# A change to a kernel

A Trainium2 kernel in raw Bass. Each change is traced through the code before it is run; then its result is given, and at the end why.

## The inputs

From the reference program:

~~~python
D_MODEL = 2048
BATCH = 1
SEQ = 256
DEPTH = 1
DEC_BATCH = 8
DEC_SEQ = 1
PAST_LEN = 2048
PAGE_SIZE = 128
CONV_WIDTH = D_MODEL // 2
RET_WIDTH = D_MODEL - CONV_WIDTH
RET_HEADS = 8
RET_HEAD_DIM = RET_WIDTH // RET_HEADS
CONV_K = 3
RET_CHUNK = 128
ROPE_BASE = 10000.0
IN_WIDTH = 3 * CONV_WIDTH + 4 * RET_WIDTH
PEER_HEADS = 8
PEER_NKEYS = 128
PEER_N = PEER_NKEYS * PEER_NKEYS
PEER_QDIM = 256
PEER_HALF = PEER_QDIM // 2
PEER_TOPK = 16
PEER_TOKEN_BLOCK = 128
EPS = 1e-6
GN_EPS = 1e-5
kernel_name = "hymba_conv_retention_peer_step"
_drawn_inputs = setup_inputs
def setup_inputs(seed: int = 0) -> dict:
    key = jax.random.key(seed)
    ks = jax.random.split(key, 16)
    f32 = jnp.float32
    nrm = lambda k, s, sc: jax.random.normal(k, s, f32) * sc
    return {
        'x_prompt': nrm(ks[0], (BATCH, SEQ, D_MODEL), 1.0),
        'x_sample': nrm(ks[1], (DEC_BATCH, DEC_SEQ, D_MODEL), 1.0),
        'state_conv': nrm(ks[2], (DEPTH, DEC_BATCH, CONV_K - 1, CONV_WIDTH), 1.0),
        'state_ret': nrm(ks[3], (DEPTH, DEC_BATCH, RET_HEADS, RET_HEAD_DIM, RET_HEAD_DIM), 1.0),
        'norm_mix_g': 1.0 + nrm(ks[4], (DEPTH, D_MODEL), 0.02),
        'w_in': nrm(ks[5], (DEPTH, D_MODEL, IN_WIDTH), D_MODEL ** -0.5),
        'conv_w': nrm(ks[6], (DEPTH, CONV_K, CONV_WIDTH), CONV_K ** -0.5),
        'ret_gn_g': 1.0 + nrm(ks[7], (DEPTH, RET_WIDTH), 0.02),
        'ret_gn_b': nrm(ks[8], (DEPTH, RET_WIDTH), 0.02),
        'w_out': nrm(ks[9], (DEPTH, D_MODEL, D_MODEL), D_MODEL ** -0.5),
        'norm_ffn_g': 1.0 + nrm(ks[10], (DEPTH, D_MODEL), 0.02),
        'peer_w_q': nrm(ks[11], (DEPTH, D_MODEL, PEER_HEADS * PEER_QDIM), D_MODEL ** -0.5),
        'peer_sub_keys': nrm(ks[12], (DEPTH, PEER_HEADS, 2, PEER_NKEYS, PEER_HALF), PEER_HALF ** -0.5),
        'peer_u': nrm(ks[13], (DEPTH, PEER_N, D_MODEL), D_MODEL ** -0.5),
        'peer_v': nrm(ks[14], (DEPTH, PEER_N, D_MODEL), PEER_HEADS ** -0.5),
        'norm_final_g': 1.0 + nrm(ks[15], (D_MODEL,), 0.02),
    }
def setup_inputs(seed=0):
    import zlib
    import numpy as np
    out = dict(_drawn_inputs(seed))
    spreads = {}
    factors = {'ret_gn_g': 11.877, 'ret_gn_b': 12.096, 'norm_final_g': 20.664, 'norm_ffn_g': 12.939}
    for name, (base, spread) in spreads.items():
        noise = np.random.default_rng([zlib.crc32(name.encode()), seed]).standard_normal(out[name].shape)
        drawn = base * np.exp(spread * noise) if base else spread * noise
        out[name] = __import__('jax').numpy.asarray(drawn.astype(out[name].dtype))
    for name, factor in factors.items():
        out[name] = (out[name] * factor).astype(out[name].dtype)
    return out
~~~

## The kernel

This version passes the check below. Parts that the changes do not touch are left out, as marked.

~~~python
from contextlib import ExitStack, contextmanager
import numpy as np
import concourse.bass as bass
from concourse import mybir
F32 = mybir.dt.float32
F32R = mybir.dt.float32r
U32 = mybir.dt.uint32
BF16 = mybir.dt.bfloat16
ALU = mybir.AluOpType
ACT = mybir.ActivationFunctionType
AX = mybir.AxisListType
P = 128
D = 2048
NPROMPT, NSAMPLE = 256, 8
T = NPROMPT + NSAMPLE
CH = D // P
HEADS = 8
HD = 128
PAST = 2048
NK, TOPK = 128, 16
SETS = 2 * HEADS
PICKS = HEADS * TOPK
EPS, GN_EPS = 1e-6, 1e-5
HALF = 8
HCOLS = HALF * P
# ... lines 26 to 31 stand in the diff
SPAN = 64
GB = 8
BATCHES = T // GB
STAGED = 3
BLOCKS = BATCHES // STAGED
QUAD = 4
QUADS = SPAN // QUAD
PARTS = 3
# ... lines 40 to 47 left out
W_MAIN = W_U0 + GROUP
TILES_ROUND = 2 * GROUP
# ... lines 50 to 87 left out
CHUNK_ORDER = [HEADS * part + h for h in range(HEADS) for part in (5, 4, 3, 6)] + \
              [HEADS * part + j for j in range(HEADS) for part in (2, 1, 0)]
CONSTS = {}
def layout_consts():
    at = 0
    for name, n in (("ones", P), ("ident", P), ("iota", P), ("cosq", T), ("sinq", T), ("cosk", T), ("sink", T),
                    ("decay", HEADS * P), ("xi", HEADS * P), ("zeta", HEADS), ("gchunk", HEADS),
                    ("gone", HEADS), ("diag", NSAMPLE), ("rows", 2 * TOPK)):
        CONSTS[name] = (at, n)
        at += n
    return at
NCONST = layout_consts()
KEEP = CONSTS["cosq"][0]
def shape_constants():
    f = np.float32
    c = np.zeros((P, NCONST), f)
    def put(name, v):
        at, n = CONSTS[name]
        c[:, at:at + n] = np.broadcast_to(np.asarray(v, f), (P, n))
    put("ones", 1.0)
# ... lines 108 to 129 left out
    at, n = CONSTS["diag"]
    c[0:STACK, at:at + n] = np.tile(np.eye(NSAMPLE), (STACK // NSAMPLE, 1))
    put("rows", ROW_STARTS + [0] + ROW_LENGTHS[:-1])
    return c
class Chain:
    def __init__(self, eng, sem):
        self.eng, self.sem, self.base, self.k = eng, sem, 0, 0
    def did(self, ins):
        ins.then_inc(self.sem, 1)
        self.k += 1
    def wait(self):
        self.eng.wait_ge(self.sem, self.base + self.k)
    @contextmanager
    def fori(self, lo, hi, per):
        base, k = self.base, self.k
        with self.eng.Fori(lo, hi) as i:
            self.base, self.k = base + k + (i - lo) * per, 0
            yield i
            assert self.k == per, f"{self.k} chained instructions in the loop's body, not {per}"
        self.base, self.k = base, k + (hi - lo) * per
def build(nc, halves, xT, conv_state, ret_state, norm_mix, conv_w, gn_g, gn_b, norm_ffn, keysT, norm_fin,
          consts, out_yT, out_conv, out_pret, out_sret):
    with ExitStack() as ctx:
        def sb(name, shape, dt=F32, scope=ctx):
            return scope.enter_context(nc.sbuf_tensor(name, shape, dt))
        def sem(name):
            return ctx.enter_context(nc.semaphore(name))
        raw = sb("raw", [P, RING, HALF, P])
        whi = sb("whi", [P, RING, HALF, P], F32R)
        wlo = sb("wlo", [P, RING, HALF, P], F32R)
        xhi = sb("xhi", [P, CH, T], F32R)
        xlo = sb("xlo", [P, CH, T], F32R)
        acc = sb("acc", [P, CH, T])
        keep = sb("keep", [P, KEEP])
        gains = sb("gains", [P, 3, CH])
        stats = sb("stats", [P, 3, T])
        meansq, rstd, newton = stats[:, 0], stats[:, 1], stats[:, 2]
        total = newton
        i1T = sb("i1T", [P, T, 2], BF16)
        i2T = sb("i2T", [P, T, 2], BF16)
        gate_parts = stats[:].rearrange("p a t -> p (a t)").bitcast(BF16)\
            .rearrange("p (n t d) -> p n t d", n=PARTS, d=2)
# ... lines 172 to 177 stand in the diff
        xglo = sb("xglo", [P, CH, T], F32R, mix)
        tables = sb("tables", [P, NCONST - KEEP], F32, mix)
        vT = sb("vT", [P, T], F32, mix)
        kT = sb("kT", [P, T], F32, mix)
        qT = sb("qT", [P, T], F32, mix)
        swapped = sb("swapped", [P, T], F32, mix)
        rot = sb("rot", [P, T], F32, mix)
        v_tok = sb("v_tok", [P, 2, P], F32, mix)
# ... lines 186 to 209 left out
        rx = sb("rx", [P, T], F32, mix)
        rx2 = sb("rx2", [P, T], F32, mix)
        squares = sb("squares", [P, SQ_RING, T], F32, mix)
# ... lines 213 to 227 left out
        def carver(region):
            at = [0]
            def carve(*shape):
                n = int(np.prod(shape))
                at[0] += n
                assert at[0] <= ROUTE
                names = " ".join("abcd"[:len(shape)])
                return region[:, at[0] - n:at[0]].rearrange(f"p ({names}) -> p {names}",
# ... lines 236 to 282 left out
        bank = [ctx.enter_context(nc.psum_tensor(f"bank{b}", [P, 512], F32)) for b in range(8)]
        ones, ident, iota = (keep[:, CONSTS[n][0]:sum(CONSTS[n])] for n in ("ones", "ident", "iota"))
# ... lines 285 to 295 left out
        warm_set = sem("warm_set")
# ... lines 297 to 304 left out
        sq_ready = sem("sq_ready")
        sq_used = sem("sq_used")
        sq_summed = sem("sq_summed")
        sum_done = sem("sum_done")
        ms_ready = sem("ms_ready")
        root_ready = sem("root_ready")
# ... lines 311 to 352 left out
        y_out = sem("y_out")
        stored = sem("stored")
# ... lines 355 to 386 left out
        def _(sp):
            def x_block(c):
                sp.dma_start(acc[:, 4 * c:4 * c + 4, :], xT[:, 4 * c:4 * c + 4, :]).then_inc(x_in[c], 16)
            def first_half(s):
                sp.dma_start(raw[:, s], halves[s]).then_inc(raw_full[s], 16)
            sp.dma_start(gains[:, 0, :], norm_mix).then_inc(gain_in, 16)
# ... lines 393 to 399 left out
            sp.dma_start(keep[:], consts[:, 0:KEEP]).then_inc(keep_in, 16)
            first_half(3)
            def fetch(n, at):
                for s in range(RING):
                    sp.wait_ge(lo_done, n + s - (RING - 1))
                    sp.dma_start(raw[:, s], halves[at + s]).then_inc(raw_full[s], 16)
            turns = 2 * GROUP // RING
            with sp.Fori(1, 2 * (C_LEAD + GROUP) // RING) as r:
                fetch(r * RING, r * RING)
            with sp.Fori(1, LEAD) as g:
                for i in range(turns):
                    fetch(2 * (C_LEAD + g * GROUP) + i * RING, 2 * u_tile(g) + i * RING)
            with sp.Fori(0, MIXED) as g:
                n = 2 * (C_MAIN + g * TILES_ROUND)
                for i in range(turns):
                    fetch(n + i * RING, 2 * u_tile(g + LEAD) + i * RING)
                for i in range(turns):
                    fetch(n + 2 * GROUP + i * RING, 2 * v_tile(g) + i * RING)
            with sp.Fori(MIXED, GROUPS - 1) as g:
                for i in range(turns):
                    fetch(2 * (C_TAIL + (g - MIXED) * GROUP) + i * RING, 2 * v_tile(g) + i * RING)
# ... lines 421 to 430 stand in the diff
        def _(pool):
            pool.wait_ge(x_in[3], 16)
            pool.dma_start(tables[:], consts[:, KEEP:NCONST]).then_inc(consts_in, 16)
            for i, g in ((1, norm_ffn), (2, norm_fin)):
                pool.dma_start(gains[:, i, :], g).then_inc(consts_in, 16)
            pool.dma_start(gn[:, 0, :], gn_g).then_inc(consts_in, 16)
            pool.dma_start(gn[:, 1, :], gn_b).then_inc(consts_in, 16)
            pool.dma_start(cw[:], conv_w).then_inc(consts_in, 16)
# ... lines 439 to 456 left out
            at, n = CONSTS["rows"]
            pool.dma_start(rows_sb.rearrange("p n a -> p (n a)"), consts[:, at:at + n]).then_inc(keys_in, 16)
# ... lines 459 to 479 left out
        def _(act):
            def hi_half(r, off):
                s = off % RING
                act.wait_ge(raw_full[s], 16 * (r + off // RING + 1))
                if not (isinstance(r, int) and RING * r + off < RING):
                    act.wait_ge(half_used, RING * r + off - (RING - 1))
                nc.scalar.copy(whi[:, s], raw[:, s]).then_inc(hi_done, 1)
            def ahead(r, k):
                hi_half(r, 2 * k + 2)
                hi_half(r, 2 * k + 3)
            def tile_done(r, k):
                act.wait_ge(half_used, RING * r + 2 * k + 2)
            def squares_of(c, n, src):
                if not (isinstance(n, int) and n < CH + 2):
                    act.wait_ge(sq_used, n - 1)
                nc.scalar.activation(pair[:, c % 2], src, ACT.Square).then_inc(sq_ready, 1)
# ... lines 496 to 501 stand in the diff
                nc.scalar.copy(swapped[0:64], bank[k][64:128, 0:T])
                nc.scalar.copy(swapped[64:128], bank[k][0:64, 0:T]).then_inc(swap_ready, 1)
# ... lines 504 to 510 stand in the diff
                if c % 4 == 0:
                    act.wait_ge(x_in[c // 4], 16)
                times_gains(0, c)
                if c == 3:
                    hi_half(0, 0)
                if c == 11:
                    hi_half(0, 1)
            def first_squares():
# ... lines 519 to 532 stand in the diff
                tiles, att, norm = steps_of(h)
                if first:
                    first_squares()
                elif loads_tiles(h):
                    ahead(r, 0)
                if att:
                    act.wait_ge(turned, h)
                    nc.scalar.copy(v_tok[:], bank[4][:, 0:2 * P].rearrange("p (c e) -> p c e", c=2))
                    nc.scalar.copy(vs_tok[:], bank[4][0:STACK, 2 * P:3 * P]).then_inc(tok_ready, 1)
                if norm:
                    root(h)
# ... lines 544 to 566 left out
                if att:
                    act.wait_ge(dev_ready, h)
                    nc.scalar.activation(gnorm[:], dev[:], ACT.Square).then_inc(dsq_ready, 1)
# ... lines 570 to 580 left out
            for c in range(CH):
                ahead(r0, c)
                act.wait_ge(x1_ready, c + 1)
                squares_of(c, CH + c, acc[:, c, :])
                times_gains(1, c)
            samp_sets = samp.rearrange("p h c k -> p (h c) k")
            def scores_out(j, b):
# ... lines 588 to 592 left out
                for t in range(2):
                    nc.scalar.activation(sc[:, b, t], bank[4 + b][:, t * NK:(t + 1) * NK], ACT.Identity,
                                         scale=r_tok[:, t:t + 1])
                nc.scalar.activation(samp_sets[0:NSAMPLE, bass.ds(j, 1)],
                                     bank[4 + b][0:NSAMPLE, 2 * NK:3 * NK].unsqueeze(1), ACT.Identity,
                                     scale=r_tok[0:NSAMPLE, 2:3]).then_inc(sc_ready, 1)
            r0 = W_Q // 2
            act.wait_ge(keys_in, 32)
            def query_tiles(i):
                for k in range(4):
# ... lines 603 to 609 stand in the diff
                    nc.scalar.copy(qs[:, k % 2], bank[k][:, 0:T]).then_inc(q_ready, 1)
                    if not (first and k == 0):
                        scores_out(i * 4 + k - 1, (k - 1) % 2)
                    act.wait_ge(x2_ready, i * 4 + k + 1)
                    nc.scalar.copy(xhi[:, bass.ds(i * 4 + k, 1), :], pair[:, k % 2].unsqueeze(1)).then_inc(x2h_ready, 1)
            query_tiles(0)
            with act.Fori(1, SETS // 4) as i:
                query_tiles(i)
            scores_out(SETS - 1, (SETS - 1) % 2)
            def gelu_out(r, k, g):
                tile_done(r, k)
                b = k % BANKS
                nc.scalar.activation(hid[:, slot_of(g, k)], bank[b][:, 0:T].unsqueeze(1), ACT.Gelu)\
# ... lines 623 to 678 left out
                v_round(g, (g - MIXED) % 2)
            load_root(2)
            r = C_TAIL // 2 + (GROUPS - 1 - MIXED) * (GROUP // 2)
            for c in range(CH):
                if c % 2 == 0 and c // 2 < GROUP - 1:
                    ahead(r, c // 2)
                act.wait_ge(bank_free[c % BANKS],
                            FREED_TAIL + (GROUPS - 1 - MIXED) * (CH // BANKS) + c // BANKS + 1)
# ... lines 687 to 693 stand in the diff
                s = off % RING
                pe.wait_ge(lo_done, RING * r + off + 1)
                for c in range(HALF):
                    for sem_, need in (waits[c] if c in waits else ()):
                        pe.wait_ge(sem_, need)
                    nc.tensor.matmul(out, whi[:, s, c], mh[c], start=start and c == 0, stop=False)
                    nc.tensor.matmul(out, whi[:, s, c], ml[c], start=False, stop=False)
                    mm = nc.tensor.matmul(out, wlo[:, s, c], mh[c], start=False, stop=stop and c == HALF - 1)
                mm.then_inc(half_used, 1)
            def out_free(o4, off):
                if o4 is None or isinstance(o4, int) and BANKS * o4 + off < BANKS:
                    return
                pe.wait_ge(bank_free[off % BANKS], o4 + off // BANKS)
            def tile(r, k, o4, off, hi_, lo_, waits=({}, {}), between=None):
                out_free(o4, off)
                b = bank[off % BANKS][:, 0:T]
                half(r, 2 * k, b, [hi_[:, c, :] for c in range(HALF)], [lo_[:, c, :] for c in range(HALF)],
                     True, False, waits[0])
                if between:
                    between()
                half(r, 2 * k + 1, b, [hi_[:, HALF + c, :] for c in range(HALF)],
                     [lo_[:, HALF + c, :] for c in range(HALF)], False, True, waits[1])
# ... lines 716 to 725 stand in the diff
            def stacked(parts):
                return parts[:].rearrange("p a b s -> p (a b s)").bitcast(F32)
            def turn(p):
                pe.wait_ge(bank_free[0], p + 1)
                pe.wait_ge(rot_ready, 2 * p + 2)
                for t in range(2):
                    nc.tensor.transpose(bank[4][:, t * P:(t + 1) * P], vT[:, t * P:(t + 1) * P], ident)
                pe.wait_ge(v_parts_ready, p + 1)
                nc.tensor.transpose(bank[4][0:STACK, 2 * P:3 * P], stacked(v_parts), ident)
                for t in range(2):
                    nc.tensor.transpose(bank[5][:, t * P:(t + 1) * P], kT[:, t * P:(t + 1) * P], ident)
                pe.wait_ge(k_parts_ready, p + 1)
                nc.tensor.transpose(bank[5][0:STACK, 2 * P:3 * P], stacked(k_parts), ident)
                for t in range(2):
                    mm = nc.tensor.matmul(bank[6][:, t * P:(t + 1) * P], kT[:, t * P:(t + 1) * P],
                                          qT[:, t * P:(t + 1) * P], start=True, stop=True)
                mm.then_inc(turned, 1)
            def states(p):
                if not (isinstance(p, int) and p == 0):
                    pe.wait_ge(ms_ready, p + 1)
                pe.wait_ge(tok_ready, p + 1)
                pe.wait_ge(att_ready, p + 1)
                for t in range(2):
                    nc.tensor.matmul(bank[7][:, t * P:(t + 1) * P], k_tok[:, t], v_tok[:, t], start=True, stop=True)
                for t in range(2):
                    mm = nc.tensor.matmul(bank[4 + t][:], ks_tok[:], v_diag[:, 4 * t:4 * t + 4, :],
                                          start=True, stop=True)
                mm.then_inc(st_done, 1)
            def outputs(p):
                pe.wait_ge(s1_ready, p + 1)
                nc.tensor.matmul(bank[6][:, 0:P], v_tok[:, 0], scored[:, 0], start=True, stop=True)
# ... lines 757 to 759 left out
                for b in range(NSAMPLE):
                    mm = nc.tensor.matmul(bank[6][:, NPROMPT + b:NPROMPT + b + 1], s_new[:, b],
                                          qT[:, NPROMPT + b:NPROMPT + b + 1], start=True, stop=True)
                mm.then_inc(o_done, 1)
            def mean(p):
                pe.wait_ge(o_ready, p + 1)
                nc.tensor.matmul(bank[7][:, 0:T], ones, oT[:], start=True, stop=True).then_inc(mean_done, 1)
            def variance(p):
                pe.wait_ge(dsq_ready, p + 1)
                nc.tensor.matmul(bank[7][:, 0:T], ones, gnorm[:], start=True, stop=True).then_inc(var_done, 1)
            def head(h):
                r, first = h * 2, isinstance(h, int) and h == 0
                tiles, att, _ = steps_of(h)
                for k, part in enumerate((turn, states, outputs, mean)):
                    if att:
                        part(h - 1)
# ... lines 776 to 789 left out
            def out_tiles(i):
                first = isinstance(i, int) and i == 0
                for k in range(4):
                    w = ({}, {})
                    if first and k == 0:
                        w = tuple({c: [(y_ready, y_turn(s * HALF + c) + 1)] for c in range(HALF)} for s in range(2))
# ... lines 796 to 801 left out
            def score(j, b):
# ... lines 803 to 805 left out
                for t, (t0, n) in enumerate(TOK):
                    mm = nc.tensor.matmul(bank[4 + b][0:n, t * NK:(t + 1) * NK], qs[:, b, t0:t0 + n],
                                          keys_sb[:, j, :], start=True, stop=True)
                mm.then_inc(sc_done, 1)
            def query_tiles(i):
                first = isinstance(i, int) and i == 0
                for k in range(4):
# ... lines 813 to 819 left out
                    half(r, 2 * k, b, [xghi[:, c, :] for c in range(HALF)], [xglo[:, c, :] for c in range(HALF)],
# ... lines 821 to 823 left out
                    else:
                        if first and k == 1:
                            pe.wait_ge(x2_ready, 1)
                            for t, (t0, n) in enumerate(TOK):
                                mm = nc.tensor.matmul(bank[7][0:n, t:t + 1], rstd[:, t0:t0 + n], ident[:, 0:1],
                                                      start=True, stop=True)
                            mm.then_inc(r_turned, 1)
                            pe.wait_ge(keys_in, 32)
                        score(i * 4 + k - 1, (k - 1) % 2)
                    half(r, 2 * k + 1, b, [xghi[:, HALF + c, :] for c in range(HALF)],
                         [xglo[:, HALF + c, :] for c in range(HALF)], False, True, w[1])
# ... lines 835 to 838 left out
            def batch(n, e):
# ... lines 840 to 842 left out
                for t in range(GB):
                    o = bank[4 + e][:, t * SPAN:(t + 1) * SPAN]
                    for part in range(PARTS):
                        mm = nc.tensor.matmul(o, onehot2[:, e, t], gated1[:, e, part, t],
                                              start=part == 0, stop=part == PARTS - 1)
                mm.then_inc(gb_used, 1)
            for k in range(GROUP):
                if k < BANKS:
                    pe.wait_ge(q_ready, SETS - BANKS + k + 1)
                    b = bank[k][:, 0:T]
                    for s in range(2):
                        w = {c: [(norm_ready, CH + s * HALF + c + 1)] for c in range(HALF)} if k == 0 else {}
                        half(C_LEAD // 2, 2 * k + s, b, [xhi[:, s * HALF + c, :] for c in range(HALF)],
                             [xlo[:, s * HALF + c, :] for c in range(HALF)], s == 0, s == 1, w)
# ... lines 857 to 866 left out
            for b, src in ((4, pick1), (5, pick2), (6, pgate)):
                for t, (t0, n) in enumerate(TOK):
                    flat = src[:, t].rearrange("p h k -> p (h k)")
                    mm = nc.tensor.transpose(bank[b][:, t0:t0 + n], flat[0:n], ident[0:n, 0:n])
            mm.then_inc(picks_turned, 1)
# ... lines 872 to 875 left out
            def v_tiles(r, k0, o4, off0, g, buf, hook):
                w_hi, w_lo = expanded(buf)
                for k in range(GROUP):
                    for s in range(2):
                        off = off0 + 2 * k + s
                        out_free(o4, off)
                        w = {0: [(w_ready, (g + 1) * GROUP)]} if k == 0 and s == 0 else {}
                        half(r, 2 * (k0 + k) + s, bank[off % BANKS][:, 0:T], [w_hi[:, c] for c in range(GROUP)],
# ... lines 884 to 897 left out
                        lambda k: None)
            for g in range(MIXED):
                rounds(g)
            for g in range(MIXED, GROUPS):
                v_round(g, (g - MIXED) % 2)
            sum_over_partitions(3)
        @block.vector
        def _(dve):
# ... lines 906 to 911 stand in the diff
                v.tensor_tensor(wlo[:, s], raw[:, s], whi[:, s].bitcast(F32), ALU.subtract).then_inc(lo_done, 1)
            def ahead(r, k):
                lo_half(r, 2 * k + 2)
                lo_half(r, 2 * k + 3)
            def tile_done(r, k):
                dve.wait_ge(half_used, RING * r + 2 * k + 2)
            def mean_square(scale, eps, src, need):
                for s_, n_ in need:
                    dve.wait_ge(s_, n_)
# ... lines 921 to 933 stand in the diff
                ins = v.scalar_tensor_tensor(out=xglo[:, c, :], in0=acc[:, c, :], scalar=gains[:, i, c:c + 1],
                                             in1=xghi[:, c, :].bitcast(F32), op0=ALU.mult, op1=ALU.subtract)
                if c % 2:
                    ins.then_inc(norm_ready, 1)
            for c in range(CH):
                times_gains_low(0, c)
                if c == 3:
                    lo_half(0, 0)
                if c == 11:
                    lo_half(0, 1)
            def add_square(c, n, of):
                dve.wait_ge(sq_ready, n + 1)
                if c == 0:
                    v.tensor_copy(total, of).then_inc(sq_used, 1)
                else:
# ... lines 949 to 963 stand in the diff
                ch.did(v.tensor_tensor(four, four, rx[:].unsqueeze(1).to_broadcast([P, 4, T]), ALU.mult))
                ch.wait()
            def rotate(dst, b, cos, sin, n):
                dve.wait_ge(swap_ready, n + 1)
                if not (isinstance(n, int) and n == 0):
                    dve.wait_ge(rot_ready, n)
                v.tensor_tensor(dst[:], bank[b][:, 0:T], table(cos), ALU.mult).then_inc(bank_free[b], 1)
                ch.did(v.tensor_tensor(rot[:], swapped[:], table(sin), ALU.mult))
                ch.wait()
                v.tensor_tensor(dst[:], dst[:], rot[:], ALU.add).then_inc(rot_ready, 1)
            def of_head(name, p, n=1):
                return table(name)[:, bass.ds(p * n, n)]
            def attention_in(p):
                dve.wait_ge(turned, p + 1)
                v.tensor_scalar(k_tok[:], bank[5][:, 0:2 * P].rearrange("p (c e) -> p c e", c=2),
                                of_head("zeta", p), None, ALU.mult)
                v.tensor_copy(ks_tok[:], bank[5][0:STACK, 2 * P:3 * P])
                v.tensor_tensor(scored[:], bank[6][:, 0:2 * P].rearrange("p (c e) -> p c e", c=2),
                                of_head("decay", p, P).unsqueeze(1).to_broadcast([P, 2, P]), ALU.mult)
                v.tensor_tensor(qx[:], qT[:, P:2 * P], of_head("xi", p, P), ALU.mult)
                dve.wait_ge(tok_ready, p + 1)
                v.tensor_tensor(v_diag[:], vs_tok[:].unsqueeze(1).to_broadcast([STACK, NSAMPLE, P]),
                                table("diag")[0:STACK].unsqueeze(2).to_broadcast([STACK, NSAMPLE, P]),
                                ALU.mult).then_inc(att_ready, 1)
            def new_states(p):
# ... lines 989 to 992 left out
                v.scalar_tensor_tensor(out=state2[:], in0=state1[:], scalar=of_head("gchunk", p),
                                       in1=bank[7][:, P:2 * P], op0=ALU.mult, op1=ALU.add)
                dve.wait_ge(s_in, (p + 1) * 16)
                for t in range(2):
                    last = v.scalar_tensor_tensor(
                        out=s_new[:, 4 * t:4 * t + 4, :], in0=s_old[:, 4 * t:4 * t + 4, :],
                        scalar=of_head("gone", p), in1=bank[4 + t][:].rearrange("p (b e) -> p b e", b=4),
                        op0=ALU.mult, op1=ALU.add)
                last.then_inc(snew_ready, 1)
            def deviation(p):
                dve.wait_ge(o_ready, p + 1)
                dve.wait_ge(mean_done, p + 1)
                v.scalar_tensor_tensor(out=dev[:], in0=bank[7][:, 0:T], scalar=-1.0 / HD, in1=oT[:],
                                       op0=ALU.mult, op1=ALU.add).then_inc(dev_ready, 1)
            def normed(p):
                reciprocal_root(p + 2)
                if not (isinstance(p, int) and p == 0):
                    dve.wait_ge(y_ready, y_turn(p) if isinstance(p, int) else p)
                ch.did(v.tensor_tensor(yv[:], dev[:], rstd, ALU.mult))
                ch.wait()
                ch.did(v.tensor_scalar(yv[:], yv[:], gn[:, 0, bass.ds(p, 1)], gn[:, 1, bass.ds(p, 1)],
                                       ALU.mult, ALU.add))
                ch.wait()
                dve.wait_ge(silu_done, p + 1)
                ch.did(v.tensor_tensor(yv[:], yv[:], silu[:], ALU.mult))
                split_y(p)
            def parts_of(x, hi, lo, ready):
                twice = x[:, NPROMPT:T].unsqueeze(1).to_broadcast([P, 2, NSAMPLE])
                ch.did(v.tensor_copy(hi, twice))
                ch.wait()
                v.tensor_tensor(lo, twice, hi.bitcast(F32), ALU.subtract).then_inc(ready, 1)
            def values_out(h):
                tile_done(h * 2, 0)
                v.tensor_tensor(vT[:], bank[0][:, 0:T], rx[:], ALU.mult).then_inc(bank_free[0], 1)
                dve.wait_ge(bank_free[0], h + 1)
                parts_of(vT, v_parts[:, :, 0], v_parts[:, :, 1], v_parts_ready)
            def gates_out(p):
                dve.wait_ge(half_used, RING * (p * 2) + 2 * BANKS)
                v.tensor_tensor(silu[:], bank[3][:, 0:T], rx[:], ALU.mult).then_inc(bank_free[3], 1)
            def head(h):
# ... lines 1033 to 1039 left out
                if norm:
                    mean_square(1.0 / HD, GN_EPS, bank[7][:, 0:T], [(var_done, h - 1)])
# ... lines 1042 to 1064 left out
                if tiles:
                    tile_done(r, 2)
                    rotate(qT, 2, "cosq", "sinq", h * 2 + 1)
                    if first:
                        ahead(r, 3)
                        ch.did(v.tensor_tensor(rx2[:], rx[:], rx[:], ALU.mult))
                if att:
                    deviation(h - 1)
            def split_y(c):
                ch.wait()
                ch.did(v.tensor_copy(xhi[:, bass.ds(c, 1), :], yv[:].unsqueeze(1)))
                ch.wait()
                v.tensor_tensor(xlo[:, bass.ds(c, 1), :], yv[:].unsqueeze(1),
# ... lines 1078 to 1084 stand in the diff
                    ahead(W_CONV // 2, k)
            def channel(c):
                r, o4, j = W_CONV // 2, W_CONV // BANKS, c
                sel = bass.ds(c, 1)
                conv_ahead(3 * j)
                dve.wait_ge(y_ready, y_turn(HEADS + c))
                ch.did(v.tensor_copy(us[:, 0:2, :], sconv[:, sel].rearrange("p c a b -> p (c a) b")))
                conv_ahead(3 * j + 1)
                bh, bc, bb = ((3 * j + n) % BANKS for n in range(3))
                tile_done(r, 3 * j)
                v.tensor_tensor(hcs[:], bank[bh][:, 0:T], rx2[:], ALU.mult).then_inc(bank_free[bh], 1)
                tile_done(r, 3 * j + 1)
                dve.wait_ge(bank_free[bh], o4 + (3 * j) // BANKS + 1)
                ch.did(v.tensor_tensor(us[:, 2, :], bank[bc][:, NPROMPT:T], hcs[:, NPROMPT:T], ALU.mult))
                v.tensor_tensor(up[:, 2:], bank[bc][:, 0:NPROMPT], hcs[:, 0:NPROMPT], ALU.mult)\
                    .then_inc(bank_free[bc], 1)
                dve.wait_ge(bank_free[bc], o4 + (3 * j + 1) // BANKS + 1)
                ch.wait()
# ... lines 1103 to 1106 left out
                v.tensor_scalar(yv[:, 0:NPROMPT], up[:, 0:NPROMPT], taps[0], None, ALU.mult)
                ch.did(v.tensor_scalar(yv[:, NPROMPT:], us[:, 0, :], taps[0], None, ALU.mult))
                for n in range(1, 3):
                    ch.wait()
                    v.scalar_tensor_tensor(out=yv[:, 0:NPROMPT], in0=up[:, n:n + NPROMPT], scalar=taps[n],
                                           in1=yv[:, 0:NPROMPT], op0=ALU.mult, op1=ALU.add)
                    ch.did(v.scalar_tensor_tensor(out=yv[:, NPROMPT:], in0=us[:, n, :], scalar=taps[n],
                                                  in1=yv[:, NPROMPT:], op0=ALU.mult, op1=ALU.add))
                conv_ahead(3 * j + 2)
                tile_done(r, 3 * j + 2)
                ch.wait()
                v.tensor_tensor(yv[:], yv[:], bank[bb][:, 0:T], ALU.mult).then_inc(bank_free[bb], 1)
                dve.wait_ge(bank_free[bb], o4 + (3 * j + 2) // BANKS + 1)
                ch.did(v.tensor_tensor(yv[:], yv[:], rx[:], ALU.mult))
# ... lines 1121 to 1124 left out
            mean_square(1.0 / HD, GN_EPS, bank[7][:, 0:T], [(var_done, HEADS)])
# ... lines 1126 to 1129 left out
            for c in range(CH):
                ahead(W_OUT // 2, c)
                tile_done(W_OUT // 2, c)
                v.tensor_tensor(acc[:, c, :], bank[c % BANKS][:, 0:T], acc[:, c, :], ALU.add).then_inc(x1_ready, 1)
                if c:
                    add_square(c - 1, CH + c - 1, pair[:, (c - 1) % 2])
                    times_gains_low(1, c - 1)
            add_square(CH - 1, 2 * CH - 1, pair[:, 1])
            times_gains_low(1, CH - 1)
            def x2_product(n, e):
# ... lines 1140 to 1142 left out
                v.scalar_tensor_tensor(out=pair[:, e:e + 1], in0=acc[:, c, :],
                                       scalar=gains[:, 1, c], in1=rstd.unsqueeze(1),
                                       op0=ALU.mult, op1=ALU.mult).then_inc(x2_ready, 1)
            def x2_low(n, e):
                dve.wait_ge(x2h_ready, n + 1)
                c = bass.ds(n, 1)
                v.tensor_tensor(xlo[:, c, :], pair[:, e:e + 1], xhi[:, c, :].bitcast(F32), ALU.subtract)\
                    .then_inc(norm_ready, 1)
            def hold():
                ch.wait()
# ... lines 1153 to 1180 left out
            def top_set(j, b, k, step=no_step):
# ... lines 1182 to 1184 left out
                ch.wait()
# ... lines 1186 to 1190 left out
                heads = bass.ds(i * 2, 2)
                for t in range(2):
                    b4 = best4[:, t].rearrange("p (h c) k -> p h c k", c=2)
                    i4 = idx4[:, t].rearrange("p (h c) k -> p h c k", c=2)
                    v.tensor_copy(sval[:, t, heads], b4)
                    last = v.tensor_copy(sidx[:, t, heads], i4)
                ch.did(last)
            def query_tiles(i):
                for k in range(4):
                    ahead(W_Q // 2 + i * 2, k)
                    if isinstance(i, int) and k == 0:
                        mean_square(1.0 / D, EPS, bank[7][:, 0:T], [(sum_done, 2)])
                        reciprocal_root(HEADS + 2)
                        x2_product(0, 0)
                        continue
                    x2_product(i * 4 + k, k % 2)
                    x2_low(i * 4 + k - 1, (k - 1) % 2)
                    if isinstance(i, int) and k == 1:
                        dve.wait_ge(r_turned, 1)
                        v.tensor_copy(r_tok[:, 0:2], bank[7][:, 0:2])
                        v.tensor_copy(r_tok[0:NSAMPLE, 2:3], bank[7][0:NSAMPLE, 2:3]).then_inc(r_tok_ready, 1)
                    top_set(i * 4 + k - 1, (k - 1) % 2, (k - 1) % 4)
                    if k == 0:
                        keep_sets(i - 1)
            query_tiles(0)
            with ch.fori(1, SETS // 4, 4 * 3 + 1) as i:
# ... lines 1217 to 1221 left out
            ch.wait()
            pace()
            def sums(out, lists, middle):
                first, second = lists
                at = 0
                for a0, na, nb in RECTS:
                    shape = middle + [na, nb]
                    k = len(middle)
                    place = (slice(None),) * k
                    o = out[place + (slice(at, at + na * nb),)]
                    o = o.rearrange("p (a b) -> p a b", a=na) if k == 1 else o.rearrange("p h (a b) -> p h a b", a=na)
                    last = v.tensor_tensor(o, first[place + (slice(a0, a0 + na),)].unsqueeze(k + 1).to_broadcast(shape),
                                           second[place + (slice(0, nb),)].unsqueeze(k).to_broadcast(shape), ALU.add)
                    at += na * nb
                return last
            def compare(n, m, with_, op):
                shape = [n, m * TOPK, TOPK // 2, 2]
                return v.tensor_tensor(marks[0:n, 0:m * TOPK * TOPK].rearrange("p (q a d) -> p q a d", a=TOPK // 2, d=2),
                                       twin[0:n, 0:m * TOPK].unsqueeze(2).to_broadcast(shape),
                                       with_[0:n].rearrange("p (a d) -> p a d", d=2).unsqueeze(1).to_broadcast(shape),
                                       op)
            def marked_sum(out, n, m, values, step):
                def view(x):
                    return x[0:n, 0:m * TOPK * TOPK].rearrange("p (m k a) -> p m k a", k=TOPK, a=TOPK)
                ch.did(v.tensor_tensor(view(marked), view(marks), values.to_broadcast([n, m, TOPK, TOPK]), ALU.mult))
                step()
                ch.wait()
                ch.did(v.tensor_reduce(out, view(marked), AX.X, ALU.add))
                ch.wait()
            def decode(n, m, places, ids1, ids2, out1, out2, step=no_step):
                def lists(x):
                    return x[0:n, 0:m * TOPK].rearrange("p (m a) -> p m a", a=TOPK)
                def pairs(x):
                    return x.rearrange("p m k -> p (m k)").unsqueeze(2).to_broadcast([n, m * TOPK, 2])
# ... lines 1256 to 1259 left out
                ch.wait()
                ch.did(compare(n, m, rows16[:, 0], ALU.is_ge))
                ch.wait()
                marked_sum(out1, n, m, lists(keys1).unsqueeze(2), step)
                marked_sum(row_of[0:n, 0:m], n, m, rows16[0:n, 1].unsqueeze(1).unsqueeze(1), step)
                step()
                ch.did(v.tensor_tensor(twin[0:n, 0:m * TOPK], pairs(places), pairs(row_of[0:n, 0:m]), ALU.subtract))
                ch.wait()
                ch.did(compare(n, m, iota16[:, 0:TOPK], ALU.is_equal))
                ch.wait()
                marked_sum(out2, n, m, lists(keys2).unsqueeze(2), step)
# ... lines 1271 to 1276 left out
            def route(h):
                sel = slice(h, h + 1)
                ch.wait()
                ch.did(v.tensor_copy(cand1.unsqueeze(2), cand[:, :, sel]))
# ... lines 1281 to 1283 left out
                ch.wait()
                v.tensor_copy(pickv[:, 0:2, sel], pval.unsqueeze(2))
                ch.did(v.tensor_copy(places[:, :, sel], ppos.unsqueeze(2)))
# ... lines 1287 to 1295 left out
            ch.wait()
# ... lines 1297 to 1302 left out
            ch.wait()
            ch.did(v.tensor_copy(pkplaces[0:n, 0], pkpos[0:n]))
            ch.wait()
# ... lines 1306 to 1312 left out
            ch.wait()
            dve.wait_ge(unpacked_in, 16 * HEADS)
            for n, t in ROWS:
                nt = t.stop - t.start
                last = v.tensor_tensor(pshift[0:n, t], pickv[0:n, t],
                                       pickv[0:n, t, :, 0:1].to_broadcast([n, nt, HEADS, TOPK]), ALU.subtract)
# ... lines 1319 to 1330 left out
            for n, t in ROWS:
                last = v.tensor_reduce(ptotal[0:n, t], pexp[0:n, t], AX.X, ALU.add)
            ch.did(last)
            ch.wait()
# ... lines 1335 to 1337 left out
            ch.wait()
            for n, t in ROWS:
                nt = t.stop - t.start
                last = v.tensor_tensor(pgate[0:n, t], pexp[0:n, t],
                                       precip[0:n, t].unsqueeze(3).to_broadcast([n, nt, HEADS, TOPK]), ALU.mult)
# ... lines 1343 to 1346 left out
            def twice(x):
                return x.unsqueeze(2).to_broadcast([P, T, 2])
# ... lines 1349 to 1351 left out
            ch.wait()
            ch.did(v.tensor_tensor(gate_rest[:, 0], bank[6][:, 0:T], gate_parts[:, 0, :, 0], ALU.subtract))
            ch.wait()
            ch.did(v.tensor_copy(gate_parts[:, 1], twice(gate_rest[:, 0])))
            ch.wait()
            ch.did(v.tensor_tensor(gate_parts[:, 2], twice(gate_rest[:, 0]), gate_parts[:, 1], ALU.subtract))
            ch.wait()
            def batch_in(n):
# ... lines 1360 to 1364 left out
                def equal(out, ids, picks, k):
                    shape = [P, GB, k // 2, 2]
                    return v.tensor_tensor(out.rearrange("p t (a d) -> p t a d", d=2),
                                           ids.rearrange("p (a d) -> p a d", d=2).unsqueeze(1).to_broadcast(shape),
                                           picks[:, tokens_of(b)].unsqueeze(2).to_broadcast(shape), ALU.is_equal)
                ch.did(equal(onehot1[:], iota16[:, half * SPAN:(half + 1) * SPAN], i1T, SPAN))
                equal(onehot2[:, e], iota16[:], i2T, P)
                ch.wait()
                shape = [P, GB, SPAN // 2, 2]
                for part in range(PARTS):
                    last = v.tensor_tensor(gated1[:, e, part].rearrange("p t (a d) -> p t a d", d=2),
                                           onehot1[:].rearrange("p t (a d) -> p t a d", d=2),
                                           gate_parts[:, part, tokens_of(b)].unsqueeze(2).to_broadcast(shape),
                                           ALU.mult)
# ... lines 1379 to 1388 left out
            def weigh(g, j, buf):
                if j < QUAD:
                    for k in (2 * j, 2 * j + 1):
# ... lines 1392 to 1397 left out
                        v.tensor_tensor(one, one, here[:, k // QUAD, :, k % QUAD], ALU.mult).then_inc(gt_ready, 1)
# ... lines 1399 to 1404 left out
            def add_out(r, k, off, j):
                dve.wait_ge(half_used, RING * r + 2 * k + j % 2 + 1)
                v.tensor_tensor(acc[:, j, :], bank[off % BANKS][:, 0:T], acc[:, j, :], ALU.add)\
                    .then_inc(bank_free[off % BANKS], 1)
# ... lines 1409 to 1441 left out
                rounds(g)
            for g in range(MIXED, GROUPS - 1):
                v_round(g, (g - MIXED) % 2)
            r = C_TAIL // 2 + (GROUPS - 1 - MIXED) * (GROUP // 2)
            for k in range(GROUP):
                if k < GROUP - 1:
                    ahead(r, k)
                for j in (2 * k, 2 * k + 1):
# ... lines 1450 to 1462 stand in the diff
    from concourse.bass_utils import run_bass_kernel_spmd
    a = np.asarray
    f = np.float32
    def tiles_of(w, order):
        n_in, n_out = w.shape
        return w.reshape(n_in // P, P, n_out // P, P)[order].transpose(2, 1, 0, 3)
    win = tiles_of(a(w_in)[0], np.arange(CH))
    wout = tiles_of(a(w_out)[0], np.r_[HEADS:2 * HEADS, 0:HEADS])
# ... lines 1471 to 1473 left out
    halves = np.empty((2 * TILES, P, HALF, P), f)
    def put(tile, block):
        n = block.shape[0]
        halves[2 * tile:2 * (tile + n)].reshape(n, 2, P, HALF, P)[:] = \
            block.reshape(n, P, 2, HALF, P).transpose(0, 2, 1, 3, 4)
# ... lines 1479 to 1482 left out
    for g in range(GROUPS):
        at = W_MAIN + g * TILES_ROUND
        if g < GROUPS - 1:
            put(at, u[(g + 1) * GROUP:(g + 2) * GROUP])
            at += GROUP
        put(at, vv[g].reshape(GROUP, P, 2 * GROUP, P))
# ... lines 1489 to 1512 left out
    y = r["yT"].transpose(2, 1, 0).reshape(T, D)
# ... lines 1514 to 1518 left out
~~~

## The check

Each version is built for the chip and then run in the instruction-level simulator with its race detector on. The run must end, and the outputs must be finite and agree with the reference within bounds. A version can fail by a data race, a semaphore race, a deadlock, NaN or inf, wrong values, a read of memory that it has not written, or a refusal by the build. The simulator fills memory that was never written with NaN and refuses most reads of bytes that still belong to an earlier tile. The race detector takes semaphore waits and drains, with what follows from them, as order. Queue order serves between TensorE's matmuls and transposes, except in the row-tile case below; on another engine it does not order a compute instruction's write after an earlier compute instruction's read, whatever the distance. It also counts as data races, when nothing orders them, two engines on one PSUM bank and 32-partition quadrant, reads included; two matmuls from different row tiles of one tiling mode into one bank and quadrant; and two Pool instructions in which different Q7 cores both read or both write the same 16 partitions, the cores being counted from each operand's start partition. A wait on an engine's compute instruction covers its earlier compute instructions. Most reads of SBUF or PSUM bytes last written under another tensor's name are refused, padding included.

## Change 1, to the kernel above

~~~diff
--- before.py
+++ after.py
@@ -26,6 +26,7 @@
 RING = 4
 BANKS = 4
 SQ_RING = 4
+FINAL = ((0, 4), (4, 4), (8, 4), (12, 2), (14, 1), (15, 1))
 STACK = 4 * NSAMPLE
 GROUP = 8
 GROUPS = NK // GROUP
@@ -172,6 +173,7 @@
         iota16 = sb("iota16", [P, NK], BF16)
         pair = sb("pair", [P, 2, T])
         warm = sb("warm", [P, 4])
+        eps = sb("eps", [P, 1])
         r_tok = sb("r_tok", [P, 3])
         mix = ExitStack()
         xghi = sb("xghi", [P, CH, T], F32R, mix)
@@ -421,10 +423,10 @@
             g = GROUPS - 1
             for i in range(turns):
                 fetch(2 * (C_TAIL + (g - MIXED) * GROUP) + i * RING, 2 * v_tile(g) + i * RING)
-            for b in range(CH // 2):
+            for b, (c, n) in enumerate(FINAL):
                 sp.wait_ge(y_out, b + 1)
-                sp.dma_start(out_yT[:, 2 * b:2 * b + 2, :], acc[:, 2 * b:2 * b + 2, :]).then_inc(stored, 16)
-            sp.wait_ge(stored, CH // 2 * 16)
+                sp.dma_start(out_yT[:, c:c + n, :], acc[:, c:c + n, :]).then_inc(stored, 16)
+            sp.wait_ge(stored, len(FINAL) * 16)
             sp.wait_ge(conv_stored, 16)
             sp.wait_ge(st_stored, 32 * HEADS)
         @block.gpsimd
@@ -496,6 +498,10 @@
             def root(n):
                 act.wait_ge(ms_ready, n)
                 nc.scalar.activation(rstd, meansq, ACT.Abs_reciprocal_sqrt).then_inc(root_ready, 1)
+            def root_of_sum(n):
+                act.wait_ge(sum_done, n)
+                nc.scalar.activation(rstd, bank[7][:, 0:T], ACT.Abs_reciprocal_sqrt, bias=eps[:], scale=1.0 / D)\
+                    .then_inc(root_ready, 1)
             def load_root(n):
                 nc.scalar.activation(warm[:, n + 1:n + 2], warm[:, 0:1], ACT.Abs_reciprocal_sqrt)
             def swap(k):
@@ -504,7 +510,7 @@
             def times_gains(i, c):
                 nc.scalar.activation(xghi[:, c, :], acc[:, c, :], ACT.Identity, scale=gains[:, i, c:c + 1])\
                     .then_inc(xh_ready, 1)
-            act.wait_ge(warm_set, 1)
+            act.wait_ge(warm_set, 2)
             load_root(0)
             act.wait_ge(gain_in, 16)
             for c in range(CH):
@@ -519,14 +525,16 @@
                 hi_half(0, 2)
                 hi_half(0, 3)
                 for c in range(CH):
-                    if c >= SQ_RING:
+                    if c >= SQ_RING + 2:
                         act.wait_ge(sq_used, c - SQ_RING + 1)
-                    nc.scalar.activation(squares[:, c % SQ_RING], acc[:, c, :], ACT.Square).then_inc(sq_ready, 1)
+                    place = squares[:, c % SQ_RING] if c > 1 else pair[:, c]
+                    nc.scalar.activation(place, acc[:, c, :], ACT.Square).then_inc(sq_ready, 1)
                     if c == HALF - 1:
                         hi_half(0, 4)
-                for off in (5, 6, 7):
+                for off in (5, 6):
                     hi_half(0, off)
-                root(1)
+                root_of_sum(1)
+                hi_half(0, 7)
                 ahead(0, 3)
             def head(h):
                 r, first = h * 2, isinstance(h, int) and h == 0
@@ -603,7 +611,7 @@
                     ahead(r0 + i * 2, k)
                     first = isinstance(i, int) and i == 0
                     if first and k == 0:
-                        root(HEADS + 2)
+                        root_of_sum(2)
                     tile_done(r0 + i * 2, k)
                     if not (first and k < 2):
                         act.wait_ge(sc_done, i * 4 + k - 1)
@@ -687,7 +695,7 @@
                 squares_of(c, 2 * CH + c, acc[:, c, :])
                 nc.scalar.activation(acc[:, c, :], acc[:, c, :], ACT.Identity, scale=gains[:, 2, c:c + 1])\
                     .then_inc(y_scaled, 1)
-            root(HEADS + 3)
+            root_of_sum(3)
         @block.tensor
         def _(pe):
             def half(r, off, out, mh, ml, start, stop, waits=()):
@@ -716,10 +724,13 @@
             def sum_over_partitions(n):
                 if n == 1:
                     pe.wait_ge(keep_in, 16)
-                    pe.wait_ge(sq_used, CH)
-                else:
-                    pe.wait_ge(sq_used, n * CH)
-                nc.tensor.matmul(bank[7][:, 0:T], ones, total, start=True, stop=True).then_inc(sum_done, 1)
+                pe.wait_ge(sq_used, n * CH - (n == 3))
+                parts = {1: (pair[:, 0], pair[:, 1]), 2: (total,), 3: (total, pair[:, 1])}[n]
+                for i, part in enumerate(parts):
+                    if n == 3 and i:
+                        pe.wait_ge(sq_ready, 3 * CH)
+                    mm = nc.tensor.matmul(bank[7][:, 0:T], ones, part, start=i == 0, stop=i == len(parts) - 1)
+                mm.then_inc(sum_done, 1)
             def norm_waits(base):
                 return tuple({c: [(norm_ready, base + (s * HALF + c) // 2 + 1)] for c in range(0, HALF, 2)}
                              for s in range(2))
@@ -906,6 +917,7 @@
             v = nc.vector
             ch = Chain(dve, dve_step)
             v.memset(warm[:, 0:1], 1.0).then_inc(warm_set, 1)
+            v.memset(eps[:], EPS).then_inc(warm_set, 1)
             def lo_half(r, off):
                 s = off % RING
                 dve.wait_ge(hi_done, RING * r + off + 1)
@@ -921,13 +933,11 @@
                 v.tensor_scalar(meansq, src, scale, eps, ALU.mult, ALU.add).then_inc(ms_ready, 1)
             def reciprocal_root(n, out=rstd):
                 dve.wait_ge(root_ready, n)
-                ch.did(v.tensor_tensor(newton, rstd, rstd, ALU.mult))
-                ch.wait()
-                ch.did(v.tensor_tensor(newton, newton, meansq, ALU.mult))
-                ch.wait()
-                ch.did(v.tensor_scalar(newton, newton, -0.5, 1.5, ALU.mult, ALU.add))
-                ch.wait()
-                ch.did(v.tensor_tensor(out, rstd, newton, ALU.mult))
+                ch.did(v.scalar_tensor_tensor(out=newton, in0=rstd, scalar=-0.5, in1=meansq, op0=ALU.mult, op1=ALU.mult))
+                ch.wait()
+                ch.did(v.tensor_tensor(newton, newton, rstd, ALU.mult))
+                ch.wait()
+                ch.did(v.scalar_tensor_tensor(out=out, in0=newton, scalar=1.5, in1=rstd, op0=ALU.add, op1=ALU.mult))
                 ch.wait()
             def times_gains_low(i, c):
                 dve.wait_ge(xh_ready, i * CH + c + 1)
@@ -949,15 +959,19 @@
                     dve.wait_ge(sq_used, n)
                     v.tensor_tensor(total, total, of, ALU.add).then_inc(sq_used, 1)
             def first_norm():
-                for c in range(CH):
-                    add_square(c, c, squares[:, c % SQ_RING])
-                    if c == HALF - 1:
+                for c in range(2, CH, 2):
+                    dve.wait_ge(sq_ready, c + 2)
+                    if c > 2:
+                        dve.wait_ge(sq_used, c)
+                    at = c % SQ_RING
+                    v.tensor_tensor(pair[:], pair[:], squares[:, at:at + 2], ALU.add).then_inc(sq_used, 2 if c > 2 else 4)
+                    if c == HALF - 2:
                         lo_half(0, 4)
                 lo_half(0, 5)
                 lo_half(0, 6)
                 mean_square(1.0 / D, EPS, bank[7][:, 0:T], [(sum_done, 1)])
+                reciprocal_root(1, rx[:])
                 lo_half(0, 7)
-                reciprocal_root(1, rx[:])
                 dve.wait_ge(consts_in, 16 * CONST_LOADS)
                 at = CONSTS["cosq"][0] - KEEP
                 four = tables[:, at:at + 4 * T].rearrange("p (n t) -> p n t", n=4)
@@ -1078,7 +1092,7 @@
                                 xhi[:, bass.ds(c, 1), :].bitcast(F32), ALU.subtract).then_inc(y_ready, 1)
             for h in range(2):
                 head(h)
-            with ch.fori(2, HEADS, 12) as h:
+            with ch.fori(2, HEADS, 11) as h:
                 head(h)
             def conv_ahead(k):
                 if k > BANKS:
@@ -1450,13 +1464,12 @@
                     add_out(r, k, j, j)
                     if j:
                         add_square(j - 1, 2 * CH + j - 1, pair[:, (j - 1) % 2])
-            add_square(CH - 1, 3 * CH - 1, pair[:, 1])
             mean_square(1.0 / D, EPS, bank[7][:, 0:T], [(sum_done, 3)])
             reciprocal_root(HEADS + 3)
             dve.wait_ge(y_scaled, CH)
-            for b in range(CH // 2):
-                two = acc[:, 2 * b:2 * b + 2, :]
-                v.tensor_tensor(two, two, rstd.unsqueeze(1).to_broadcast([P, 2, T]), ALU.mult).then_inc(y_out, 1)
+            for c, n in FINAL:
+                part = acc[:, c:c + n, :]
+                v.tensor_tensor(part, part, rstd.unsqueeze(1).to_broadcast([P, n, T]), ALU.mult).then_inc(y_out, 1)
 def kernel(x_prompt, x_sample, state_conv, state_ret, norm_mix_g, w_in, conv_w, ret_gn_g, ret_gn_b, w_out,
            norm_ffn_g, peer_w_q, peer_sub_keys, peer_u, peer_v, norm_final_g):
     import concourse.bacc as bacc
~~~

### Trace

1. The hunks in order.
   - FINAL is added: (c, n) runs of 4, 4, 4, 2, 1, 1 chunks.
   - `eps` [P,1] F32 is added in SBUF.
   - SP stores `acc` in FINAL pieces; `y_out` and `stored` counts change.
   - ACT gains `root_of_sum`, which reads bank[7] and `eps` and writes `rstd`, incrementing `root_ready`.
   - `warm_set` is awaited at 2.
   - `first_squares`: chunks 0 and 1 go to `pair`, the rest to the ring; the root moves before `hi_half(0, 7)`.
   - The query and final roots become `root_of_sum(2)` and `root_of_sum(3)`.
   - PE `sum_over_partitions` sums one or two parts into bank[7].
   - DVE memsets `eps`.
   - `reciprocal_root` has three chained instructions instead of four.
   - `first_norm` adds pairs of squares; `rx` is computed before `lo_half(0, 7)`.
   - The `ch.fori` count goes from 12 to 11.
   - The last `add_square` goes, and the final product follows FINAL.

2. FINAL covers 0-3, 4-7, 8-11, 12-13, 14, 15, which is 16 chunks. DVE increments `y_out` once per piece, six times; SP waits for b + 1 = 1..6, then for `stored` at 96. Each piece is written before its increment. This closes.

3. `eps` is written by `v.memset(eps[:], EPS).then_inc(warm_set, 1)`, the second increment after the memset of `warm`. ACT's `act.wait_ge(warm_set, 2)` precedes every root. The argument `eps` of `mean_square` shadows the buffer only inside that function. A [P,1] SBUF bias is a legal pointer operand according to the Trainium skill's "ScalarE: Activation LUTs". The growth in space is tiny.

4. Does the squares ring still hold? Chunks 0, 1 go to `pair`; 2, 3 to slots 2, 3; 4, 5 to slots 0, 1, all without a wait. Each of those is a first use. Chunk 6 reuses slot 2 and waits `sq_used` >= 3. The first DVE add (c = 2) waits `sq_ready` >= 4 and increments by 4, so 4 means slots 2, 3 were read. Chunk 8 waits for 5; the add at c = 4 brings 6, after reading slots 0, 1. Chunk 10 waits for 7, and the add at c = 6 brings 8. Chunk 14 waits for 11 and chunk 15 for 12; the add at c = 10 brings 12. The last add, c = 14, brings 16. DVE's own read after write on `pair` waits for `sq_used` >= c: 4 at c = 4, 14 at c = 14, each reached by the add before it. The ring closes.

5. PE sum 1 waits `n * CH - (n == 3)` = 16 and reads both halves of `pair`, start on the first and stop on the second. That is one group in bank[7] with T = 264 columns, inside 512. The next printed writer of `pair` is `squares_of(c, CH + c, ...)` on ACT without a `sq_used` wait for c = 0, 1. ACT has passed `act.wait_ge(sum_done, n)` in `root_of_sum(1)`, so PE's reads are over.

6. Sum 2 waits for 32 and reads `total`. Sum 3 waits for 47, which is the add of chunk 14; then its second matmul waits `sq_ready` >= 48, so chunk 15 is in `pair[:, 1]`. The removed add of chunk 15 is replaced by that matmul. ACT's chunk 15 square waits `sq_used` >= 46, the add of chunk 13, which was the last reader of `pair[:, 1]`. No remaining printed wait needs `sq_used` = 48.

7. Newton: newton = (rstd * -0.5) * meansq, then times rstd, then (newton + 1.5) * rstd. This equals rstd * (1.5 - 0.5 * meansq * rstd²), as before. ACT computes the root of sum / D + EPS, the same argument as `meansq`. Every dependent pair has `ch.wait()` between. The chained count per root falls from 4 to 3, and a loop head has one root, in `normed`, so 12 becomes 11.

8. Does moving the root before `hi_half(0, 7)` close a cycle? ACT waits `sum_done` >= 1, which needs PE's sum. PE's place for that sum is left out. In the old code DVE ran `lo_half(0, 7)` after `mean_square`, which waits for `sum_done`, so PE's sum already had to come before its half 7. ACT's move adds only the same need. DVE waits `root_ready` >= 1 before `lo_half(0, 7)`, and ACT's root does not need that half. No cycle.

9. Who reads bank[7] after sum 1? DVE: `mean_square(1.0 / D, EPS, bank[7][:, 0:T], [(sum_done, 1)])`, whose only wait for the bank is `sum_done` >= 1. Its `tensor_scalar` reads columns 0-263 on all 128 partitions. ACT: `act.wait_ge(sum_done, n)`, then the activation reads the same `bank[7][:, 0:T]`. Does anything order the two reads?
   - The old `root(1)` waited for `ms_ready`, incremented by DVE's read, and read only SBUF. `root_of_sum` has no `ms_ready` wait.
   - ACT's preceding waits in `hi_half(0, 5)` and `(0, 6)` are `raw_full` and `half_used` >= 2 and 3, set by DMA and PE. PE depends on DVE's lo halves 0 to 2, none of which comes after the DVE read.
   - DVE's preceding wait is `lo_half(0, 6)`, `hi_done` >= 7, incremented by ACT before its root.
   - DVE's `root_ready` wait comes after its own read of the bank, so it does not order that read behind ACT's.
   Both reads are released by the same PE increment and are unordered either way.

10. These two reads of the same bytes, by ACT and DVE, would be harmless in SBUF. In PSUM they are not: the Trainium skill's "PSUM — Partial Sum Buffer" puts ScalarE read with VectorE read on one bank and quadrant among the collisions, with wrong data. The check also names reads as a data race. All four quadrants of bank 7 are shared here.

11. The pattern recurs. `root_of_sum(2)` on ACT and `mean_square(..., [(sum_done, 2)])` on DVE are both released by the second sum; `root_of_sum(3)` and `[(sum_done, 3)]` by the third. In the head loop `root(h)` still waits `ms_ready` and reads SBUF `meansq`, so heads are not affected.

12. The later PE write of bank 7, in `states(0)`, waits `tok_ready` and `att_ready`, which ACT and DVE increment after their bank reads. That side is ordered.

13. The rings, counts, Newton step, final sum and stores hold. The fault is the unordered pair of reads of bank 7 by ACT and DVE, met already at the first norm and independent of values. Increments of 2 and 4 on `sq_used` are a minor doubt, with a single incrementing engine. The forecast is a data race reported as a PSUM bank conflict.

Verdict before the run: it fails with a data race (chance of passing: 4 in 100).

### Result

The version failed with a data race.

~~~text
PsumBankConflict: PSUM bank conflict (core 0): DVE READ(bank7) and the earlier Activation READ(bank7) both use PSUM bank 7, partitions 0-31, and nothing orders them: the earlier instruction is Activation instruction #41 and engine DVE is only synchronized with Activation instructions through #40.
Prior Instruction I-1025 : ACT Activation wait:S[sum_done]>=1 out=[dt.float32@stats_set+264:[[792, 128], [1, 264]]] in=[dt.float32@bank7_set:[[512, 128], [1, 264]], dt.float32@eps_set:[[1, 128], [1, 1]], 0.00048828125, 0] func=ActivationFunctionType.Abs_reciprocal_sqrt  update:S[root_ready]++1
Current Instruction I-21808 : DVE TensorScalarPtr wait:S[sum_done]>=1 out=[dt.float32@stats_set:[[792, 128], [1, 264]]] in=[dt.float32@bank7_set:[[512, 128], [1, 264]], 0.00048828125, 0.000001] op0=AluOpType.mult reverse0=False op1=AluOpType.add reverse1=False apply_transpose=False is_tensor_scalar_addr=False is_scalar_tensor_tensor=False is_tensor_tensor_scan=False negate_second_output=False  update:S[ms_ready]++1
~~~

## Trying a fix

Steps 9 to 11 found this fault. Bank 7 is read by Activation I-1025, `root_of_sum(1)`, and by DVE I-21808, `mean_square`. Both wait only for `sum_done` >= 1, and DVE is synchronized with Activation through #40, one short of the read, #41. Sums 2 and 3 repeat it. The dropped `ms_ready` wait also ordered DVE's `meansq` write before `reciprocal_root` reads it.

~~~diff
--- before.py
+++ after.py
@@ -934,4 +934,5 @@
             def reciprocal_root(n, out=rstd):
                 dve.wait_ge(root_ready, n)
+                dve.wait_ge(ms_ready, n)
                 ch.did(v.scalar_tensor_tensor(out=newton, in0=rstd, scalar=-0.5, in1=meansq, op0=ALU.mult, op1=ALU.mult))
                 ch.wait()
@@ -970,5 +971,5 @@
                 lo_half(0, 5)
                 lo_half(0, 6)
-                mean_square(1.0 / D, EPS, bank[7][:, 0:T], [(sum_done, 1)])
+                mean_square(1.0 / D, EPS, bank[7][:, 0:T], [(sum_done, 1), (root_ready, 1)])
                 reciprocal_root(1, rx[:])
                 lo_half(0, 7)
@@ -1214,5 +1215,5 @@
                     ahead(W_Q // 2 + i * 2, k)
                     if isinstance(i, int) and k == 0:
-                        mean_square(1.0 / D, EPS, bank[7][:, 0:T], [(sum_done, 2)])
+                        mean_square(1.0 / D, EPS, bank[7][:, 0:T], [(sum_done, 2), (root_ready, HEADS + 2)])
                         reciprocal_root(HEADS + 2)
                         x2_product(0, 0)
@@ -1465,5 +1466,5 @@
                     if j:
                         add_square(j - 1, 2 * CH + j - 1, pair[:, (j - 1) % 2])
-            mean_square(1.0 / D, EPS, bank[7][:, 0:T], [(sum_done, 3)])
+            mean_square(1.0 / D, EPS, bank[7][:, 0:T], [(sum_done, 3), (root_ready, HEADS + 3)])
             reciprocal_root(HEADS + 3)
             dve.wait_ge(y_scaled, CH)
~~~

At all three sums DVE now reads bank 7 only after ACT's root has completed. That root needs no DVE step beyond the sum, so no cycle forms. The `ms_ready` wait in `reciprocal_root` orders the read of `meansq` behind its write; its count equals that of `root_ready`, since each root pairs with one `mean_square`. Chained counts and space do not change. The remaining risks are a hidden fault in left-out lines and the larger increments on `sq_used`. Chance of passing: 86 in 100.

The patched version passed the check.

The pass shows that the four added waits together close the reported conflict and leave no fault that the check sees; the patched version was not run on a chip. The patch is a cure. It gives up the overlap of DVE's `mean_square` read with ACT's root at the three sums, while ACT still roots the sum directly. No run tested the `ms_ready` wait alone. Its count rests partly on left-out lines of the head loop.

## Why change 1 failed

The deciding rule is in the check's text and in the Trainium skill's "PSUM — Partial Sum Buffer": two engines on one bank and quadrant collide, reads included. Before the change, `act.wait_ge(ms_ready, n)` put ACT's root behind DVE's bank read, and the root read SBUF `meansq`. That page measured ScalarE-read with VectorE-read raising `PSUM_COLLISION`, mostly with wrong data, so a chip would be harmed whenever the reads overlap.

The trace in hindsight. The forecast was right, and by the real cause. Step 9 decided it, with step 10 supplying the rule; both hold. Step 11's further pairs, at the second and third sums, stand in the failing code by the same lines but no run shows them; the patched version orders all three through `root_ready`. Step 7's "Every dependent pair has `ch.wait()` between" is too wide: the write of `meansq` in `mean_square` is not a chained instruction, and at the three sums `root_ready` no longer covers it. The patched version waits for `ms_ready` there, though no run reported that pair. Step 8 rested on PE's left-out place for the sum, and step 5 on printed writers of `pair` only. The pass settles for the simulator the kept ring, chain counts, FINAL stores and increments of 2 and 4 on `sq_used`.

To carry over. When an engine is changed to read a PSUM result directly instead of an SBUF value that another engine made from it, check that every access by another engine to the same bank and quadrant, reads included, is ordered with the new read; a shared wait on the producing matmul orders neither reader behind the other. Check too what else the dropped wait ordered.
